# A change to a kernel

A Trainium2 kernel in raw Bass. Each change is traced through the code before it is run; then its result is given, and at the end why.

## The inputs

From the reference program:

~~~python
D_MODEL = 1024
BATCH = 1
SEQ = 1024
DEPTH = 1
N_META = 16
HEAD_DIM = 64
ATTN_HEADS = 8
ATTN_WIDTH = ATTN_HEADS * HEAD_DIM
CONV_WIDTH = D_MODEL - ATTN_WIDTH
CONV_GROUPS = CONV_WIDTH // HEAD_DIM
CONV_K = 3
BLOCK_Q = 128
N_EXPERT_GROUPS = 4
EXPERTS_PER_GROUP = 8
N_EXPERTS = N_EXPERT_GROUPS * EXPERTS_PER_GROUP
TOP_K = 2
D_EXPERT = 512
EXPERT_BLOCK = 128
EPS = 1e-6
MASK_VALUE = -1e30
SPLIT_SIZES = (ATTN_WIDTH, ATTN_WIDTH, ATTN_WIDTH, ATTN_HEADS, CONV_WIDTH, CONV_WIDTH, CONV_WIDTH)
PROJ_COLS = sum(SPLIT_SIZES)
SPLIT_POINTS = tuple(int(p) for p in np.cumsum(SPLIT_SIZES)[:-1])
kernel_name = "hymba_fox_shortconv_hiermoe_block"
_drawn_inputs = setup_inputs
def setup_inputs(seed: int = 0) -> dict:
    key = jax.random.key(seed)
    ks = jax.random.split(key, 20)
    def nrm(k, shape, scale):
        return jax.random.normal(k, shape, jnp.float32) * scale
    return {
        "x": nrm(ks[0], (BATCH, SEQ, D_MODEL), 1.0),
        "meta_tokens": nrm(ks[1], (N_META, D_MODEL), 1.0),
        "norm_mix_g": 1.0 + nrm(ks[2], (DEPTH, D_MODEL), 0.02),
        "w_in": nrm(ks[3], (DEPTH, D_MODEL, PROJ_COLS), D_MODEL ** -0.5),
        "b_forget": jax.random.uniform(ks[4], (DEPTH, ATTN_HEADS), jnp.float32, 1.0, 5.0),
        "q_norm_g": 1.0 + nrm(ks[5], (DEPTH, HEAD_DIM), 0.02),
        "k_norm_g": 1.0 + nrm(ks[6], (DEPTH, HEAD_DIM), 0.02),
        "conv_w": nrm(ks[7], (DEPTH, CONV_K, CONV_WIDTH), CONV_K ** -0.5),
        "attn_out_g": 1.0 + nrm(ks[8], (DEPTH, ATTN_WIDTH), 0.02),
        "conv_out_g": 1.0 + nrm(ks[9], (DEPTH, CONV_WIDTH), 0.02),
        "w_out": nrm(ks[10], (DEPTH, D_MODEL, D_MODEL), D_MODEL ** -0.5),
        "norm_ffn_g": 1.0 + nrm(ks[11], (DEPTH, D_MODEL), 0.02),
        "w_router_group": nrm(ks[12], (DEPTH, D_MODEL, N_EXPERT_GROUPS), D_MODEL ** -0.5),
        "b_router_group": nrm(ks[13], (DEPTH, N_EXPERT_GROUPS), 0.01),
        "w_router_expert": nrm(ks[14], (DEPTH, D_MODEL, N_EXPERTS), D_MODEL ** -0.5),
        "b_router_expert": nrm(ks[15], (DEPTH, N_EXPERTS), 0.01),
        "w_gate": nrm(ks[16], (DEPTH, N_EXPERTS, D_MODEL, D_EXPERT), D_MODEL ** -0.5),
        "w_up": nrm(ks[17], (DEPTH, N_EXPERTS, D_MODEL, D_EXPERT), D_MODEL ** -0.5),
        "w_down": nrm(ks[18], (DEPTH, N_EXPERTS, D_EXPERT, D_MODEL), D_EXPERT ** -0.5),
    }
def setup_inputs(seed=0):
    import zlib
    import numpy as np
    out = dict(_drawn_inputs(seed))
    spreads = {}
    factors = {'q_norm_g': 3.452,
     'k_norm_g': 3.147,
     'attn_out_g': 3.227,
     'conv_out_g': 3.105,
     'norm_ffn_g': 2.898,
     'b_router_group': 6.689,
     'b_router_expert': 5.342}
    for name, (base, spread) in spreads.items():
        noise = np.random.default_rng([zlib.crc32(name.encode()), seed]).standard_normal(out[name].shape)
        drawn = base * np.exp(spread * noise) if base else spread * noise
        out[name] = __import__('jax').numpy.asarray(drawn.astype(out[name].dtype))
    for name, factor in factors.items():
        out[name] = (out[name] * factor).astype(out[name].dtype)
    return out
~~~

## The kernel

This version passes the check below. Parts that the changes do not touch are left out, as marked.

~~~python
import concourse.bass as bass
from concourse import mybir
from contextlib import ExitStack
F32 = mybir.dt.float32
BF16 = mybir.dt.bfloat16
I32 = mybir.dt.int32
U32 = mybir.dt.uint32
F32R = mybir.dt.float32r
ALU = mybir.AluOpType
ACT = mybir.ActivationFunctionType
AX = mybir.AxisListType
P = 128
D = 1024
KT = D // P
T = 1024
NT = T // P
# ... lines 17 to 23 left out
PAIRS = H // 2
UNITS = PAIRS * T // P
BIG = 3e38
NG = 4
NE = 32
# ... lines 29 to 37 left out
FIXED = 2
NOWHERE = 1 << 20
WC = 8 + NE
# ... lines 41 to 51 left out
class Plan:
    def __init__(self, nc, at, end):
        self.nc, self.at, self.end = nc, at, end
    def __call__(self, name, shape, dt=F32):
        n = 1
        for s in shape[1:]:
            n *= s
        size = n * (2 if dt == BF16 else 4)
        t = self.nc.alloc_sbuf_tensor_at(name, list(shape), dt, offset=self.at)
        self.at += -(-size // 32) * 32
        assert self.at <= self.end, (name, self.at, self.end)
# ... lines 63 to 99 stand in the diff
    jobs = []
    for c in range(CT):
# ... lines 102 to 104 left out
    toks = [NT] + list(range(NT))
# ... lines 106 to 136 left out
def build(nc, x, meta, g_mix, w_in, b_forget, gq, gk, conv_w, g_attn, g_conv, w_out, g_ffn,
          w_rg, b_rg, w_re, b_re, w_gate, w_up, w_down, out):
    ctx = ExitStack()
    with ctx:
        def sem(name):
            return ctx.enter_context(nc.semaphore(name))
        top = BASE + 212864
        small = Plan(nc, BASE, BASE + 24000)
# ... lines 145 to 151 left out
        ones64 = small("ones64", [P, P], F32R)
        l2 = small("l2", [P, H, HD])
# ... lines 154 to 159 stand in the diff
        br_b = small("br_b", [P, WC])
        stat = small("stat", [P, 2, H])
        ms = small("ms", [P, 4])
# ... lines 163 to 165 left out
        lgt = small("lgt", [P, WC])
# ... lines 167 to 191 left out
        idxg = small("idxg", [P, 2], I32)
# ... lines 193 to 199 left out
        p.at = x_at + 4 * KT * AW
# ... lines 201 to 210 left out
        p.at = qT_at + 66560
# ... lines 212 to 268 left out
        scol = o_("scol", [1, COLS], I32)
        a_ = Plan(nc, A0, conv_at)
# ... lines 271 to 277 stand in the diff
        wol = a_("wol", [P, CT, D], F32R)
        probs = a_("probs", [P, 2, 2, KEYS])
        metas = a_("metas", [P, H, META])
        metamin = a_("metamin", [P, H])
        pT_odd = a_("pT_odd", [P, 2 * (NT + 1) * P])
        lgc = a_("lgc", [WC, P])
        row_codes = a_("row_codes", [P, NT])
        first_code = a_("first_code", [P, 2, FIXED])
        first_sum = a_("first_sum", [P, FIXED])
        first_rows = a_("first_rows", [P, FIXED], I32)
# ... lines 288 to 314 left out
        rank_hot = oc("rank_hot", [P, 2, P])
# ... lines 316 to 342 left out
        ps = ctx.enter_context(nc.psum_tensor("ps", [P, 8, 512], F32))
        OB = 6
        big = ps[:, :, :].rearrange("p b n -> p (b n)")
        def buf(job, width, rows=P):
# ... lines 347 to 363 left out
        params = sem("params")
# ... lines 365 to 398 left out
        x_used = sem("x_bank_used")
# ... lines 400 to 408 left out
        pt_made = sem("pt_made")
# ... lines 410 to 416 stand in the diff
        rsa_ready = sem("rsa_ready")
# ... lines 418 to 420 left out
        wo_first_in = sem("wo_first_in")
# ... lines 422 to 428 stand in the diff
        gate_ask = sem("gate_ask")
# ... lines 430 to 436 left out
        first_rows_in = sem("first_rows_in")
        routing_operands = sem("routing_operands_ready")
# ... lines 439 to 456 left out
        idx_ready = sem("idx_ready")
# ... lines 458 to 467 left out
        def wait_x_made(eng, job):
            eng.wait_ge(x_made, XTURN[job] + 1)
        def wait_x_used(eng, job):
            eng.wait_ge(x_used, XTURN[job] + 1)
# ... lines 472 to 507 left out
            return t[:, KT // 2 * n:KT // 2 * (n + 1), 0:size]
# ... lines 509 to 515 stand in the diff
        block = ctx.enter_context(nc.Block())
        @block.sync
        def _(sp):
            w_in_k = w_in.rearrange("(k p) c -> p k c", p=P)
            def load_x(n):
                t = toks[n]
                src = meta[:, :] if t == NT else x[P * t:P * (t + 1), :]
                sp.dma_start(xin[0:rows(t), n, :], src).then_inc(x_in[n], 16)
            def load_chunk(u):
                if u in (2, 3, 4):
                    sp.wait_ge(chunk_low, split(u - 2, 1))
                if u > Z0:
                    sp.wait_ge(chunk_low, split(u - 1, 1))
                if u == 0:
                    sp.dma_start(raw_a[:, :, 0:P], w_in_k[:, :, COL_B:COL_B + P]).then_inc(win_in[u], 16)
# ... lines 531 to 537 left out
                else:
                    a, b = chunk_cols(u)
                    sp.dma_start(chunk_raw[u][:, :, 0:b - a], w_in_k[:, :, a:b]).then_inc(win_in[u], 16)
# ... lines 541 to 548 left out
            wait_made(sp, ("V", NT - 1, 0))
            for n in range(2):
                sp.wait_ge(z_out[n], 16 * NT)
            for k in range(CT):
                sp.dma_start(wo[:, k, :], w_out[P * k:P * (k + 1), :]).then_inc(wo_in if k else wo_first_in, 16)
            sp.dma_start(gffn_b[:, :], g_ffn.partition_broadcast(P)).then_inc(wo_in, 16)
            ck_rows = dram_ck.rearrange("(h n) -> h n", h=H)
            for i in range(NT):
                if i < NT - 1:
                    for c in range(PAIRS):
                        sp.wait_ge(scores_taken, 2 * (PAIRS * i + c) + 2)
                        at = META + P * i
                        for h in (2 * c, 2 * c + 1):
                            sp.dma_start(ck(h)[:, at:at + P], ck_rows[h, at:at + P].partition_broadcast(P)
                                         ).then_inc(ck_back[c], 16)
                if i == 0:
                    sp.wait_ge(wol_ready, CT)
# ... lines 566 to 571 stand in the diff
                dst, src, landed = {"g": (wg, w_gate, wg_in), "u": (wu, w_up, wu_in), "d": (wd, w_down, wd_in)}[m]
                sp.dma_start(dst[:, e, :, :], src[e].rearrange("(p k) f -> p k f", p=P)).then_inc(landed[e], 16)
# ... lines 574 to 576 left out
            sp.wait_ge(xg_in[0], 16)
            wait_x_made(sp, ("L", R7))
            for m in "ud":
                first_load(m, 1)
            def load_matrix(m, e, b, s):
                src = {"g": w_gate, "u": w_up, "d": w_down}[m]
                sp.wait_ge(done_with[m][s], b // 2 + counted[m][s])
                sp.dma_start(raw[m][:, s, :, :], src[e].rearrange("o (p k) f -> p (o k) f", p=P)
                             ).then_inc(w_in_sems[m][s], 16)
            sp.wait_ge(route_ready, 1)
            sp.wait_ge(blocks_ready, 1)
# ... lines 588 to 605 left out
            for s in range(2):
                sp.wait_ge(done_with["g"][s], last // 2 + 1)
            sp.wait_ge(h1_out, 16 * NT)
            for t in range(NT):
                sp.dma_start(h1t[:, t, :], dram_h1[P * t:P * (t + 1), :]).then_inc(y_in[t], 16)
            sp.wait_ge(all_out, 1)
            for t in range(NT):
                for dst, src in ((y0, ys[P * t:P * (t + 1), :]),
                                 (y1, ys[T + P * t:T + P * (t + 1), :])):
                    sp.dma_start(dst[:, t, :], src).then_inc(y_in[t], 16)
        @block.gpsimd
        def _(pool):
            count = [0]
            def then(ins):
                count[0] += 1
                ins.then_inc(pool_step, 1)
                pool.wait_ge(pool_step, count[0])
# ... lines 623 to 642 left out
            for k in range(2):
                then(nc.gpsimd.iota(aux[:, k, :], pattern=[[P, NT]], base=T * k, channel_multiplier=1))
# ... lines 645 to 648 left out
            nc.gpsimd.memset(tab[:], NOWHERE).then_inc(consts, 1)
            slow = dict(allow_slow_non_contiguous=True)
            pool.dma_start(wr[:, :, 0:NG], w_rg.rearrange("(k p) c -> p k c", p=P), **slow).then_inc(params, 16)
# ... lines 652 to 657 stand in the diff
            pool.dma_start(bf_b[:, :], b_forget.partition_broadcast(P)).then_inc(params, 16)
            pool.dma_start(gqk_b[:, 0, :], gq.partition_broadcast(P)).then_inc(params, 16)
            pool.dma_start(gqk_b[:, 1, :], gk.partition_broadcast(P)).then_inc(params, 16)
            pool.dma_start(br_b[:, 0:NG], b_rg.partition_broadcast(P)).then_inc(params, 16)
            pool.dma_start(br_b[:, WC - NE:], b_re.partition_broadcast(P)).then_inc(params, 16)
# ... lines 663 to 684 left out
            for n in (1, 0):
# ... lines 686 to 694 left out
                for h in range(H // 2):
                    own = half_ck[:, h, META:].rearrange("p (t k) -> p t k", k=P)
                    nc.gpsimd.tensor_tensor(own, own, maskf[:, :].unsqueeze(1).broadcast_to([P, NT, P]),
                                            ALU.add).then_inc(ck_masked[n], 1)
            pool.wait_ge(slots_clear, 16)
            def place(i):
                pool.wait_ge(slot_ready, i + 1)
                for k in range(2):
                    nc.gpsimd.indirect_dma_start(
                        out=dram_slots[:, :], in_=aux[:, k, i:i + 1], in_offset=None,
                        out_offset=bass.IndirectOffsetOnAxis(ap=sloti[:, k, i:i + 1].bitcast(U32), axis=0),
                        bounds_check=last_slot, oob_is_err=False).then_inc(slots_out, 16)
            last_slot = pool.to_reg(P * TABC - 1)
            dealt_rows = dram_slots.rearrange("(c a k) n -> a c (k n)", c=RUN, a=DEAL)
            for i in range(NT):
                if 0 < i < NT - 1:
                    place(i - 1)
                elif i:
                    pool.wait_ge(slots_out, 16 * 2 * (NT - 2))
                    pool.dma_start(first_rows[:, :], dealt_rows[:, :, 0:FIXED],
                                   allow_slow_non_contiguous=True).then_inc(first_rows_in, 16)
# ... lines 716 to 730 stand in the diff
            nc.gpsimd.iota(expert[:, :], pattern=[[0, 1]], base=0, channel_multiplier=1,
                           allow_small_or_imprecise_dtypes=True).then_inc(codes_ready, 1)
# ... lines 733 to 740 left out
            pool.wait_ge(rows_out, 32 * NT - 16)
            for s in range(2):
                pool.wait_ge(idx_ready, s + 1)
# ... lines 744 to 747 left out
                pool.sem_inc(yb_free, 1)
            pool.sem_inc(yb_free, 1)
            place(NT - 1)
            pool.dma_start(dram_u2[2 * T - P:, :], u2[:, :]).then_inc(rows_out, 16)
            pool.wait_ge(slots_out, 16 * 2 * NT)
            nc.gpsimd.memset(tab[:, TABC:], NOWHERE).then_inc(pool_step, 1)
# ... lines 754 to 758 left out
            pool.wait_ge(rows_out, 32 * NT)
# ... lines 760 to 767 left out
            def gather(b, s, n_idx):
                pool.wait_ge(x_turned, b - 1)
                nc.gpsimd.tensor_copy(idxg[:, s:s + 1], column(b, bcol)).then_inc(idx_ready, 1)
                pool.wait_ge(idx_ready, n_idx)
                pool.sem_inc(pool_pass, 1)
# ... lines 773 to 776 left out
            def scatter(b, s, n_idx):
                nc.gpsimd.tensor_copy(idxs[:, s:s + 1], column(b, scol)).then_inc(idx_ready, 1)
                pool.wait_ge(idx_ready, n_idx)
                pool.wait_ge(y_taken, b + 2)
                pool.sem_inc(pool_pass, 1)
# ... lines 782 to 785 left out
            def free_result(s, n):
                pool.wait_ge(ys_out[s], 16 * n)
                pool.sem_inc(yb_free, 1)
# ... lines 789 to 810 left out
        def _(pe):
            mm = nc.tensor.matmul
# ... lines 813 to 878 left out
            def turn_cum():
# ... lines 880 to 882 left out
                b0 = 3 * side(job)
# ... lines 884 to 921 left out
            def times_v(u, part, parts):
# ... lines 923 to 929 left out
                for j in range(n * part // parts, n * (part + 1) // parts):
                    t = (j - 1) % (NT + 1)
                    for a in range(2):
                        h = 2 * c + a
                        m = a * n + j
                        last = mm(ps[HD * a:HD * (a + 1), OB, P * c:P * (c + 1)], v[:, t, HD * h:HD * (h + 1)],
# ... lines 936 to 941 stand in the diff
                    pe.wait_ge(x_used, x_before(job))
                b0 = x_bank(job)
                if kind == "M":
                    pe.wait_ge(l2_ready, i + 1)
                    for c in range(CT):
                        mm(ps[:, b0, P * c:P * (c + 1)], l2[:, 2 * c:2 * c + 2, :].rearrange("p h d -> p (h d)"),
                           ident[:, :], start=(c == 0), stop=False)
                    pe.wait_ge(asq_ready, i + 1)
                    last = mm(ps[:, b0, :], blockones[:, :], asq[:, :], start=False, stop=True)
                elif kind in ("W0", "W1"):
# ... lines 952 to 955 left out
                    for k in range(CT):
# ... lines 957 to 975 stand in the diff
                elif kind == "MS":
                    for a in range(2):
# ... lines 978 to 980 left out
                        for c in range(PAIRS):
                            last = mm(ps[:, b0, META * (2 * c + a):META * (2 * c + a + 1)],
# ... lines 983 to 986 left out
                elif kind == "G":
                    pe.wait_ge(both_ready, i + 1)
# ... lines 989 to 998 stand in the diff
                    pe.wait_ge(routing_operands, 3)
                    mm(ps[0:NE, b0, 0:3], tris[0:NE, 0:NE], kinds[:, :], start=True, stop=True)
                    last = mm(ps[0:NE, b0, 3:6], ones[0:NE, 0:NE], kinds[:, :], start=True, stop=True)
                else:
                    pe.wait_ge(routing_operands, 4)
                    for n in range(STEPS):
                        last = mm(ps[0:1, b0, 0:COLS], codes[:, n:n + 1], placehot[:, n, :],
                                  start=(n == 0), stop=(n == STEPS - 1))
                last.then_inc(x_made, 1)
            def stream(bank, n):
                for _ in range(n):
                    mm(ps[:, bank, :], ones64[:, :], ones64[:, :].unsqueeze(1).broadcast_to([P, 4, P]),
                       start=True, stop=True)
# ... lines 1012 to 1072 left out
            for u in range(UNITS + 2):
                if u < UNITS:
# ... lines 1075 to 1092 stand in the diff
                if u >= 2:
# ... lines 1094 to 1100 stand in the diff
                extra(kind, i)
            stream(3, 6)
# ... lines 1103 to 1201 left out
        def _(act):
            count = [0]
            A = nc.scalar.activation
            def then(ins):
                count[0] += 1
                ins.then_inc(act_step, 1)
                act.wait_ge(act_step, count[0])
# ... lines 1209 to 1266 left out
            for c in range(CT):
# ... lines 1268 to 1271 left out
                b0 = 3 * side(job)
# ... lines 1273 to 1284 left out
            for n, t in enumerate(toks):
                job, r = ("V", t, 1), rows(t)
                wait_made(act, job)
                b0 = 3 * side(job)
# ... lines 1289 to 1307 left out
            def copy_heads(n):
# ... lines 1309 to 1315 left out
                A(dst, turned_heads(n).rearrange("p (h n) -> p h n", h=HH // 2)[:, :, 0:r],
                  ACT.Copy).then_inc(heads_out, 1)
            for n, job in enumerate(qk):
# ... lines 1319 to 1325 left out
                if n == CT_AT:
# ... lines 1327 to 1331 left out
                    b0 = 3 * side(job)
                    A(ckT[:, META:].rearrange("p (b n) -> p b n", b=2), ps[0:H, b0:b0 + 2, :], ACT.Copy,
                      scale=-1.0).then_inc(ck_turned, 1)
                    A(ckT[:, 0:META], ps[0:H, b0 + 2, 0:META], ACT.Copy, scale=-1.0).then_inc(ck_turned, 1)
                    act.wait_ge(ck_turned, 2)
                    act.sem_inc(used[side(job)], 1)
# ... lines 1338 to 1350 left out
            def evict(u, g):
# ... lines 1352 to 1356 left out
                A(pT[u % 2][:, P * at:P * (at + n)], turn_buf(g, n), ACT.Copy).then_inc(pt_out[0], 1)
# ... lines 1358 to 1363 left out
            def extra(kind, i):
                if kind == "ASQ":
                    act.wait_ge(o_taken, i + 1)
                    if i:
                        wait_x_made(act, ("M", i - 1))
                    A(asq[:, :], ot[:, :], ACT.Square).then_inc(asq_ready, 1)
                elif kind == "ARS":
                    job = ("M", i)
                    wait_x_made(act, job)
# ... lines 1373 to 1379 stand in the diff
                elif kind == "AH":
                    act.wait_ge(aT_ready, i + 1)
                    if i:
                        wait_x_made(act, ("W1", i - 1))
                    A(aTh[:, :, :], aT[:, :, :], ACT.Copy).then_inc(aTh_ready, 1)
                elif kind == "URS":
# ... lines 1386 to 1391 stand in the diff
                    A(gratio[:, :], top8[:, 1, 1:2], ACT.Exp, bias=ngm[:, 1:2]).then_inc(gate_exp, 1)
                else:
                    job = (kind, i)
                    wait_x_made(act, job)
# ... lines 1396 to 1405 stand in the diff
                extras(u, "a")
# ... lines 1407 to 1409 left out
                if u < UNITS:
# ... lines 1411 to 1418 left out
                if 2 <= u < 2 + CT:
                    act.wait_ge(wo_ready, u - 1)
                    A(woh[:, u - 2, :], wo[:, u - 2, :], ACT.Copy).then_inc(woh_ready, 1)
                extras(u, "d")
            def high(m, b, s, after):
# ... lines 1424 to 1427 left out
                for n in range(2):
                    A(flat_half(wh[m][:, :, :], n), flat_half(raw_kf(m, s), n), ACT.Copy).then_inc(w_high[m], 1)
# ... lines 1430 to 1436 left out
            nc.scalar.sem_inc(done_with["d"][1], 1)
            nc.scalar.sem_inc(hid_turned, 1)
            nc.scalar.sem_inc(x_taken, 1)
            nc.scalar.sem_inc(h_taken, 1)
            def high_x(b, s):
                act.wait_ge(x_turned, b + 1)
                A(xh[s][:, :, :].rearrange("p k n -> p (k n)"), big[:, 0:D], ACT.Copy).then_inc(xh_ready, 1)
            def take_x(b):
                act.wait_ge(x_turned, b + 1)
                A(xa[:, :, :].rearrange("p k (a c) -> p (k a) c", a=DEAL),
                  big[:, 0:D].rearrange("p (k a c) -> p (k a) c", k=KT, a=DEAL)[:, :, 0:HALF // DEAL],
                  ACT.Copy).then_inc(x_taken, 1)
# ... lines 1449 to 1456 left out
            def high_hidden(b):
                act.wait_ge(hid_turned, b + 2)
                A(hh[:, :, :].rearrange("p k n -> p (k n)"), ps[:, 4, :], ACT.Copy).then_inc(hh_ready, 1)
            def take_hidden(b):
                act.wait_ge(hid_turned, b + 2)
                A(ha[:, :, :], ps[:, 4, :].rearrange("p (k n) -> p k n", k=FT)[:, :, HALF:],
                  ACT.Copy).then_inc(h_taken, 1)
# ... lines 1464 to 1520 left out
        def _(dve):
            count = [0]
            V = nc.vector
            def then(ins):
                count[0] += 1
                ins.then_inc(dve_step, 1)
                dve.wait_ge(dve_step, count[0])
            def bc(ap, shape):
                return ap.unsqueeze(2).broadcast_to(shape)
# ... lines 1530 to 1561 left out
            dve.wait_ge(consts, 2)
            dve.wait_ge(params, 16 * NPAR)
# ... lines 1564 to 1569 stand in the diff
                                       ALU.mult, ALU.mult).then_inc(conv_done, 1)
            for c in range(CT):
# ... lines 1572 to 1574 left out
                b0 = 3 * side(job)
# ... lines 1576 to 1590 left out
                V.tensor_tensor(y, y, buf(job, T), ALU.mult).then_inc(used[side(job)], 1)
# ... lines 1592 to 1617 left out
            for part in range(2):
                for t in range(NT):
# ... lines 1620 to 1622 left out
                    V.tensor_tensor(zx[:, t, :], zx[:, t, :], ps[:, 3 * side(job), :],
                                    ALU.add).then_inc(used[side(job)], 1)
# ... lines 1625 to 1631 left out
            for n, job in enumerate(qk):
# ... lines 1633 to 1637 left out
                V.tensor_reduce(stat[0:r, n % 2, 0:HH], sq[0:r, :].rearrange("p (h d) -> p h d", h=HH), AX.X,
                                ALU.add).then_inc(ss_ready, 1)
# ... lines 1640 to 1650 left out
                else:
                    dve.sem_inc(kn_ready, 1)
# ... lines 1653 to 1657 left out
            def extra(kind, i):
                if kind == "SQ":
                    dve.wait_ge(probs_ready, 2 * PAIRS * (i + 1))
                    if i:
                        wait_x_made(dve, ("M", i - 1))
# ... lines 1663 to 1669 left out
                elif kind == "A":
                    dve.wait_ge(rsa_ready, i + 1)
                    if i:
                        wait_x_made(dve, ("W1", i - 1))
# ... lines 1674 to 1679 left out
                elif kind in ("W0", "W1"):
# ... lines 1681 to 1683 left out
                    own = h1b[:, 512 * int(kind[1]):512 * (int(kind[1]) + 1)]
                    V.tensor_tensor(own, ps[:, x_bank(job), :], own, ALU.add).then_inc(x_used, 1)
                elif kind == "U2":
# ... lines 1687 to 1710 stand in the diff
                    wait_x_made(dve, job)
                    if i:
                        wait_x_made(dve, ("LT", i - 1))
                    V.tensor_copy(lgc[:, :], ps[0:WC, x_bank(job), 0:P]).then_inc(x_used, 1)
                elif kind == "LT":
                    job = ("LT", i)
# ... lines 1717 to 1723 stand in the diff
                    then(V.max_index(top8i[:, 0, :], top8[:, 0, :], lgt[:, 0:8]))
                    then(V.tensor_copy(gsel[:, :], top8i[:, 0, 0:1]))
                    then(V.tensor_scalar(rk2[:, 0, :], iotag[:, :], gsel[:, :], NEG, ALU.not_equal, ALU.mult))
                    then(V.tensor_tensor(rk2[:, 1, :], lgt[:, WC - NE:], rk2[:, 0, :], ALU.add))
# ... lines 1728 to 1733 left out
                    V.tensor_tensor(prev[:, i + 1, :], prev[:, i, :], both[:, i, :], ALU.add).then_inc(both_ready, 1)
                    V.tensor_scalar(ngm[:, :], top8[:, :, 0], -1.0, None, ALU.mult).then_inc(gate_ask, 1)
                elif kind == "MS":
                    job = ("MS", i)
                    wait_x_made(dve, job)
                    for n in range(2):
# ... lines 1740 to 1746 left out
                        else:
                            mine.then_inc(x_used, 1)
                    wait_x_used(dve, job)
                    then(V.tensor_reduce(metamin[:, :], metas[:, :, :], AX.X, ALU.min))
                elif kind == "G":
                    job = ("G", i)
                    wait_x_made(dve, job)
                    V.tensor_tensor(rk2[:, :, :], one[:, :, :],
                                    ps[:, x_bank(job), 0:NE].unsqueeze(1).broadcast_to([P, 2, NE]),
                                    ALU.mult).then_inc(x_used, 1)
                    wait_x_used(dve, job)
                    then(V.tensor_reduce(rank[:, :], rk2[:, :, :], AX.X, ALU.add))
                elif kind == "CODE":
                    for k in range(2):
                        then(V.tensor_scalar(first_code[:, k, :], iota128[:, 0:FIXED], expid[:, k, i:i + 1],
                                             row_codes[:, i:i + 1], ALU.is_equal, ALU.mult))
                elif kind == "HOT":
                    if i == R6:
                        dve.wait_ge(codes_ready, 2)
                        extra("CODE", i)
# ... lines 1767 to 1787 stand in the diff
                                         lim[:, :].unsqueeze(1).broadcast_to([P, 2, 7]), ALU.is_ge))
                    then(V.tensor_reduce(jblk[:, :], over7[:, :, :], AX.X, ALU.add))
                    then(V.scalar_tensor_tensor(rank[:, :], rank[:, :], float(TABC), expid[:, :, i], ALU.mult, ALU.add))
                    V.scalar_tensor_tensor(sloti[:, :, i], jblk[:, :], float(NE - P * TABC), rank[:, :],
                                           ALU.mult, ALU.add).then_inc(slot_ready, 1)
# ... lines 1793 to 1797 left out
            def take_scores(u, a):
# ... lines 1799 to 1808 left out
                V.tensor_tensor_reduce(out=probs[:, u % 2, a, b:w], in0=big[:, 1024 * a:1024 * a + w - b],
                                       in1=ck(h)[:, b:w], scale=-1.0,
                                       scalar=metamin[:, h:h + 1] if b else BIG, op0=ALU.add, op1=ALU.min,
                                       accum_out=negmax[:, u % 2, a:a + 1]).then_inc(scores_taken, 1)
            def evict(u, g):
                dve.wait_ge(pt_made, turns_before(u, 0) + turns_before(u, 1) + g + 1)
                if u >= 2:
                    dve.wait_ge(pv_done, u - 1)
                n = len(turns(u)[g])
# ... lines 1818 to 1824 stand in the diff
            for u in range(UNITS + 2):
                n = len(turns(u - 1)) if 1 <= u <= UNITS else 0
                extras(u, "a")
                if u < UNITS:
# ... lines 1829 to 1863 left out
            def low_x(b, nth, s):
                dve.wait_ge(xh_ready, nth + 1)
                V.tensor_tensor(xl[s][:, :, :].rearrange("p k n -> p (k n)"), big[:, 0:D],
# ... lines 1867 to 1873 stand in the diff
            extra("HOT", R7)
            job = ("CNT", 0)
            wait_x_made(dve, job)
            V.tensor_copy(cnt[:, :], ps[0:NE, x_bank(job), 0:1]).then_inc(x_used, 1)
            wait_x_used(dve, job)
            extra("FIRST", R7)
# ... lines 1880 to 1883 left out
            V.tensor_tensor(small_one, free_expert[:, :], big_one, ALU.subtract).then_inc(routing_operands, 1)
# ... lines 1885 to 1889 left out
            V.tensor_copy(sums[:, :], ps[0:NE, x_bank(job), 0:6]).then_inc(x_used, 1)
# ... lines 1891 to 1905 left out
            V.tensor_scalar(plan[0:1, 2:3], spare[0:1, :], -2.0, None, ALU.add).then_inc(route_ready, 1)
# ... lines 1907 to 1924 left out
            V.tensor_tensor(placehot[:, :, :], bc(place_p[:, :], [NE, STEPS, COLS]),
                            iota128[0:NE, 0:COLS].unsqueeze(1).broadcast_to([NE, STEPS, COLS]),
                            ALU.is_equal).then_inc(routing_operands, 1)
# ... lines 1928 to 2020 left out
~~~

## The check

Each version is built for the chip and then run in the instruction-level simulator with its race detector on. The run must end, and the outputs must be finite and agree with the reference within bounds. A version can fail by a data race, a semaphore race, a deadlock, NaN or inf, wrong values, a read of memory that it has not written, or a refusal by the build. The simulator fills memory that was never written with NaN and refuses most reads of bytes that still belong to an earlier tile.

## Change 1, to the kernel above

~~~diff
--- before.py
+++ after.py
@@ -63,37 +63,43 @@
         return t
 def first_step(r):
     return PAIRS * r + PAIRS + 2
+PE_EXTRA = {(0, "d"): "M", (1, "c"): "W0", (1, "d"): "W1", (2, "c"): "U0", (2, "d"): "U1",
+            (3, "c"): "L", (3, "d"): "LT", (5, "b"): "G"}
 META_STEP = UNITS - PAIRS - 2
+DVE_EXTRA = {(-1, "d"): "SQ", (0, "a"): "O", (1, "a"): "A", (1, "b"): "AL", (1, "d"): "W0",
+             (2, "a"): "W1", (2, "b"): "U2", (2, "d"): "U0", (3, "a"): "U1", (3, "d"): "L", (4, "a"): "LT",
+             (4, "d"): "RT", (5, "c"): "G", (6, "c"): "GT"}
 FOLLOWS = {"G": "S"}
-PE_EXTRA = {(0, "d"): "M", (1, "d"): "W0", (2, "b"): "W1", (3, "b"): "U0", (3, "d"): "U1",
+ACT_EXTRA = {(0, "b"): "ASQ", (1, "a"): "ARS", (1, "b"): "AH", (2, "a"): "URS", (2, "d"): "U0", (5, "d"): "GE"}
+PE_LATER = {(0, "d"): "M", (1, "d"): "W0", (2, "b"): "W1", (3, "b"): "U0", (3, "d"): "U1",
             (4, "b"): "L", (4, "c"): "LT", (5, "b"): "G"}
-DVE_EXTRA = {(-1, "d"): "SQ", (0, "a"): "O", (1, "a"): "A", (1, "b"): "AL", (1, "d"): "W0",
+DVE_LATER = {(-1, "d"): "SQ", (0, "a"): "O", (1, "a"): "A", (1, "b"): "AL", (1, "d"): "W0",
              (2, "c"): "W1", (3, "a"): "U2", (3, "c"): "U0", (4, "a"): "U1", (4, "b"): "L", (4, "c"): "LT",
              (4, "d"): "RT", (5, "c"): "G", (6, "c"): "GT"}
-ACT_EXTRA = {(0, "b"): "ASQ", (1, "a"): "ARS", (1, "b"): "AH", (2, "d"): "URS", (3, "c"): "U0", (5, "d"): "GE"}
-def extras_at(table, step, place):
-    return [(kind, r) for r in reversed(range(NT)) for (rel, at), kind in table.items()
+ACT_LATER = {(0, "b"): "ASQ", (1, "a"): "ARS", (1, "b"): "AH", (2, "d"): "URS", (3, "c"): "U0", (5, "d"): "GE"}
+def extras_at(tables, step, place):
+    return [(kind, r) for r in reversed(range(NT)) for (rel, at), kind in tables[r >= NT - 2].items()
             if at == place and step == first_step(r) + rel and step < UNITS + 2]
 R7, R6 = NT - 1, NT - 2
-PE_TAIL = [("M", R7), ("L", R6), ("LT", R6), ("W0", R7), ("G", R6), ("W1", R7), ("FIRST", R6), ("U0", R7), ("U1", R7), ("L", R7),
+PE_TAIL = [("M", R7), ("G", R6), ("W0", R7), ("W1", R7), ("U0", R7), ("U1", R7), ("L", R7),
            ("LT", R7), ("G", R7), ("CNT", 0), ("FIRST", R7), ("KIND", 0)]
-DVE_TAIL = [("O", R7), ("U1", R6), ("A", R7), ("L", R6), ("AL", R7), ("LT", R6), ("RT", R6), ("GL", 0), ("W0", R7),
-            ("G", R6), ("W1", R7), ("HOT", R6), ("U2", R7), ("FIRST", R6), ("S", R6), ("GT", R6), ("U0", R7), ("U1", R7), ("GL", 1),
-            ("L", R7), ("LT", R7), ("RT", R7)]
-ACT_TAIL = [("ASQ", R7), ("ARS", R7), ("AH", R7), ("GH", 0), ("GE", R6), ("URS", R7), ("U0", R7)]
-BEFORE_TURNS = {}
-STREAMED = { ("W0", R7): 9, ("FIRST", R6): 8, ("U0", R7): 3, ("L", R7): 3, ("LT", R7): 2, ("G", R7): 10,
+DVE_TAIL = [("O", R7), ("LT", R6), ("RT", R6), ("A", R7), ("AL", R7), ("G", R6), ("HOT", R6), ("S", R6),
+            ("GT", R6), ("W0", R7), ("GL", 0), ("W1", R7), ("U0", R7), ("U1", R7), ("ROWS", R7), ("GL", 1), ("L", R7),
+            ("LT", R7), ("RT", R7)]
+ACT_TAIL = [("ASQ", R7), ("ARS", R7), ("AH", R7), ("GE", R6), ("GH", 0), ("U0", R7), ("URS", R7), ("U2", R7)]
+STREAMED = {("G", R6): 6, ("W0", R7): 6, ("U1", R7): 2, ("L", R7): 2, ("LT", R7): 2, ("G", R7): 10,
             ("FIRST", R7): 3, ("KIND", 0): 6}
-XJOBS = [job for u in range(UNITS + 2) for place in "abcd" for job in extras_at(PE_EXTRA, u, place)]
+XJOBS = [job for u in range(UNITS + 2) for place in "abcd" for job in extras_at((PE_LATER, PE_EXTRA), u, place)]
 XJOBS.insert(XJOBS.index(("M", META_STEP // PAIRS - 1)), ("MS", NT - 1))
 TAIL_FROM = len(XJOBS)
 XJOBS += PE_TAIL + [("PLACE", 0)]
 XTURN = {job: n for n, job in enumerate(XJOBS)}
+OWN_BANK = {("G", R6): 2, ("FIRST", R7): 0}
 def x_bank(job):
-    if job == ("G", R6):
-        return 2
-    n = XTURN[job] - TAIL_FROM - (XTURN[job] > XTURN[("G", R6)])
-    return 5 if n >= 0 and n % 2 == 0 else 7
+    if job in OWN_BANK:
+        return OWN_BANK[job]
+    n = len([other for other in XJOBS[TAIL_FROM:XTURN[job]] if other not in OWN_BANK])
+    return 5 if XTURN[job] >= TAIL_FROM and n % 2 == 0 else 7
 def x_before(job):
     return max([n + 1 for n in range(XTURN[job]) if x_bank(XJOBS[n]) == x_bank(job)], default=0)
 def ring_jobs():
@@ -154,6 +160,7 @@
         wr = small("wr", [P, KT, WC])
         gattnT = small("gattnT", [P, CT])
         gconvT = small("gconvT", [P, CT])
+        gffnT = small("gffnT", [P, KT])
         convwT = small("convwT", [P, 3, CT])
         bf_b = small("bf_b", [P, H])
         gqk_b = small("gqk_b", [P, 2, HD])
@@ -271,7 +278,7 @@
         wo = Plan(nc, A0, conv_at)("wo", [P, CT, D])
         h1b = a_("h1b", [P, D])
         u2 = a_("u2", [P, D])
-        u2T = a_("u2T", [P, KT, P])
+        h1T = a_("h1T", [P, KT, P])
         a_.at = A0 + 4 * CT * D
         gffn_b = a_("gffn_b", [P, D])
         woh = a_("woh", [P, CT, D], F32R)
@@ -410,7 +417,7 @@
         pt_out = [sem("pt_out_even"), sem("pt_out_odd")]
         pv_done = sem("pv_done")
         o_taken = sem("o_taken")
-        u2T_first = sem("first_half_of_u2T")
+        h1T_first = sem("first_half_of_h1T")
         asq_ready = sem("asq_ready")
         exact_ready = sem("exact_ready")
         l2_ready = sem("l2_ready")
@@ -422,7 +429,7 @@
         xr_in = sem("xr_in")
         u2rs_ready = sem("u2rs_ready")
         u2_ready = sem("u2_ready")
-        u2_first_half = sem("first_half_of_last_u2")
+        u2_scaled = sem("last_rows_scaled")
         rows_out = sem("u2_rows_out")
         h1_out = sem("h1_rows_out")
         route_ready = sem("route_ready")
@@ -509,7 +516,7 @@
         def weights(u, s, k, n):
             w = chunk_parts[u][s]
             return w[k // (KT // 2)][:, k % (KT // 2), 0:n] if w is wk_low_0 else w[:, k, 0:n]
-        NPAR = 12
+        NPAR = 13
         def turn_buf(g, n):
             at = (2560 if g % 2 else 2048 + P)
             return big[:, at:at + P * n]
@@ -566,6 +573,7 @@
                 else:
                     sp.wait_ge(h1_out, 16 * i)
                     sp.wait_ge(u2_ready, i)
+                    wait_x_made(sp, ("U1", i - 1))
                 sp.dma_start(h1b[:, :], dram_part[P * i:P * (i + 1), :]).then_inc(xr_in, 16)
             sp.wait_ge(pv_done, UNITS)
             def first_load(m, e):
@@ -652,6 +660,7 @@
             pool.dma_start(wr[:, :, WC - NE:], w_re.rearrange("(k p) c -> p k c", p=P), **slow).then_inc(params, 16)
             pool.dma_start(gattnT[:, :], g_attn.rearrange("(k p) -> p k", p=P), **slow).then_inc(params, 16)
             pool.dma_start(gconvT[:, :], g_conv.rearrange("(k p) -> p k", p=P), **slow).then_inc(params, 16)
+            pool.dma_start(gffnT[:, :], g_ffn.rearrange("(k p) -> p k", p=P), **slow).then_inc(params, 16)
             for n in range(3):
                 pool.dma_start(convwT[:, n, :], conv_w[n].rearrange("(k p) -> p k", p=P),
                                **slow).then_inc(params, 16)
@@ -716,15 +725,19 @@
                     pool.wait_ge(pv_done, UNITS)
                     nc.gpsimd.iota(dealt[:, :].rearrange("p (a c) -> p a c", a=DEAL), pattern=[[1, DEAL], [DEAL, RUN]], base=0,
                                    channel_multiplier=0, allow_small_or_imprecise_dtypes=True).then_inc(codes_ready, 1)
+                    pool.wait_ge(first_rows_in, 16)
+                    place(R6)
                 wait_x_used(pool, ("W1", i))
                 pool.dma_start(dram_h1[P * i:P * (i + 1), :], h1b[:, :]).then_inc(h1_out, 16)
                 if i == 1:
                     nc.gpsimd.iota(row_codes[:, :], pattern=[[P, NT]], base=-NOWHERE, channel_multiplier=1,
                                    allow_small_or_imprecise_dtypes=True).then_inc(codes_ready, 1)
+                if i == R7:
+                    pool.wait_ge(u2_scaled, 1)
+                    nc.gpsimd.tensor_tensor(u2[:, :], u2[:, :], gffn_b[:, :], ALU.mult).then_inc(u2_ready, 1)
                 pool.wait_ge(u2_ready, i + 1)
                 for k in range(2 if i < NT - 1 else 1):
                     pool.dma_start(dram_u2[T * k + P * i:T * k + P * (i + 1), :], u2[:, :]).then_inc(rows_out, 16)
-            place(R6)
             nc.gpsimd.memset(xg[:], 0.0).then_inc(pool_step, 1)
             count[0] += 1
             pool.wait_ge(pool_step, count[0])
@@ -936,6 +949,12 @@
                                   pT[u % 2][:, P * m:P * (m + 1)], start=(j == 0), stop=(j == n - 1))
                 if part == parts - 1:
                     last.then_inc(pv_done, 1)
+            def first_rows_of(i):
+                pe.wait_ge(routing_operands, i - R6 + 1)
+                for k in range(2):
+                    last = mm(ps[:, x_bank(("FIRST", R7)), 0:FIXED], rank_hot[:, k, :], first_code[:, k, :],
+                              start=(i == R6 and k == 0), stop=(i == R7 and k == 1))
+                return last
             def extra(kind, i):
                 job = (kind, i)
                 if x_before(job):
@@ -957,19 +976,17 @@
                         last = three(ps[:, b0, :], [a[:, k, :] for a in (aTh, aTl)],
                                      [w[:, k, 512 * j:512 * (j + 1)] for w in (woh, wol)], k, CT - 1)
                 elif kind in ("U0", "U1"):
-                    stream(b0, BEFORE_TURNS.get(job, 0))
-                    if kind == "U0" and i == R7:
-                        pe.wait_ge(u2_first_half, 1)
-                    else:
-                        pe.wait_ge(u2_ready, i + 1)
+                    wait_x_used(pe, ("W" + kind[1], i))
                     for m in range(KT // 2):
                         k = KT // 2 * int(kind[1]) + m
-                        last = nc.tensor.transpose(ps[:, b0, P * m:P * (m + 1)], u2[:, P * k:P * (k + 1)],
+                        last = nc.tensor.transpose(ps[:, b0, P * m:P * (m + 1)], h1b[:, P * k:P * (k + 1)],
                                                    ident[:, :])
                 elif kind == "L":
+                    if i == R7:
+                        first_rows_of(R6)
                     wait_x_used(pe, ("U1", i))
                     for k in range(KT):
-                        last = mm(ps[0:WC, b0, 0:P], wr[:, k, :], u2T[:, k, :], start=(k == 0), stop=(k == KT - 1))
+                        last = mm(ps[0:WC, b0, 0:P], wr[:, k, :], h1T[:, k, :], start=(k == 0), stop=(k == KT - 1))
                 elif kind == "LT":
                     wait_x_used(pe, ("L", i))
                     last = nc.tensor.transpose(ps[:, b0, 0:WC], lgc[:, :], ident[0:WC, 0:WC])
@@ -989,10 +1006,7 @@
                     mm(ps[:, b0, 0:NE], tris[:, :], both[:, i, :], start=True, stop=False)
                     last = mm(ps[:, b0, 0:NE], ones[:, :], prev[:, i, :], start=False, stop=True)
                 elif kind == "FIRST":
-                    pe.wait_ge(routing_operands, i - R6 + 1)
-                    for k in range(2):
-                        last = mm(ps[:, b0, 0:FIXED], rank_hot[:, k, :], first_code[:, k, :],
-                                  start=(k == 0), stop=(k == 1))
+                    last = first_rows_of(i)
                 elif kind == "CNT":
                     last = mm(ps[0:NE, b0, 0:1], prev[:, NT, :], ones[:, 0:1], start=True, stop=True)
                 elif kind == "KIND":
@@ -1075,18 +1089,18 @@
                     scores(u)
                 if u < first_step(0):
                     stream(7, 3)
-                for kind, i in extras_at(PE_EXTRA, u, "a"):
+                for kind, i in extras_at((PE_LATER, PE_EXTRA), u, "a"):
                     extra(kind, i)
                 n = len(turns(u - 1)) if 1 <= u <= UNITS else 0
                 for g in range(min(2, n)):
                     turn(u - 1, g)
                 if u >= 2:
                     times_v(u - 2, 0, 2)
-                for kind, i in extras_at(PE_EXTRA, u, "b"):
+                for kind, i in extras_at((PE_LATER, PE_EXTRA), u, "b"):
                     extra(kind, i)
                 for g in range(2, min(4, n)):
                     turn(u - 1, g)
-                for kind, i in extras_at(PE_EXTRA, u, "c"):
+                for kind, i in extras_at((PE_LATER, PE_EXTRA), u, "c"):
                     extra(kind, i)
                 if u == META_STEP:
                     extra("MS", NT - 1)
@@ -1094,7 +1108,7 @@
                     times_v(u - 2, 1, 2)
                 for g in range(4, n):
                     turn(u - 1, g)
-                for kind, i in extras_at(PE_EXTRA, u, "d"):
+                for kind, i in extras_at((PE_LATER, PE_EXTRA), u, "d"):
                     extra(kind, i)
             for kind, i in PE_TAIL:
                 stream(3, STREAMED.get((kind, i), 0))
@@ -1373,7 +1387,7 @@
                     if i:
                         act.wait_ge(aT_ready, i)
                     if i == R7:
-                        wait_x_used(act, ("U1", R6))
+                        wait_x_used(act, ("LT", R6))
                     A(rsa[:, :], ps[:, x_bank(job), :], ACT.Ln).then_inc(x_used, 1)
                     wait_x_used(act, job)
                     A(rsa[:, :], rsa[:, :], ACT.Exp, scale=-0.5).then_inc(rsa_ready, 1)
@@ -1386,6 +1400,10 @@
                     wait_x_used(act, ("W1", i))
                     then(A(u2sq[:, :], h1b[:, :], ACT.Square, accum_out=ms[:, 2:3]))
                     inv_root(ms[:, 2:3], ms[:, 2:3], 1.0 / D).then_inc(u2rs_ready, 1)
+                elif kind == "U2":
+                    act.wait_ge(u2rs_ready, i + 1)
+                    act.wait_ge(rows_out, 32 * i)
+                    A(u2[:, :], h1b[:, :], ACT.Copy, scale=ms[:, 2:3]).then_inc(u2_scaled, 1)
                 elif kind == "GE":
                     act.wait_ge(gate_ask, i + 1)
                     A(gex[:, :], lgt[:, 0:NG], ACT.Exp, bias=ngm[:, 0:1], accum_out=gsum[:, :])
@@ -1396,10 +1414,10 @@
                     if i:
                         wait_x_made(act, ("L", i - 1))
                     ks = slice(KT // 2 * int(kind[1]), KT // 2 * (int(kind[1]) + 1))
-                    A(u2T[:, ks, :].rearrange("p k n -> p (k n)"), ps[:, x_bank(job), :],
-                      ACT.Copy).then_inc(u2T_first, 1)
+                    A(h1T[:, ks, :].rearrange("p k n -> p (k n)"), ps[:, x_bank(job), :],
+                      ACT.Copy).then_inc(h1T_first, 1)
             def extras(u, place):
-                for kind, i in extras_at(ACT_EXTRA, u, place):
+                for kind, i in extras_at((ACT_LATER, ACT_EXTRA), u, place):
                     extra(kind, i)
             for u in range(UNITS + 2):
                 n = len(turns(u - 1)) if 1 <= u <= UNITS else 0
@@ -1564,6 +1582,7 @@
             dve.wait_ge(exact_ready, 1)
             then(V.tensor_scalar(gqk_b[:, 0, :], gqk_b[:, 0, :], HD ** -0.5, None, ALU.mult))
             then(V.tensor_tensor(gqk_b[:, 0, :], gqk_b[:, 0, :], gqk_b[:, 1, :], ALU.mult))
+            then(V.tensor_tensor(wr[:, :, :], wr[:, :, :], bc(gffnT[:, :], list(wr.shape)), ALU.mult))
             def conv_norm(c):
                 dve.wait_ge(rsb_ready, c + 1)
                 V.scalar_tensor_tensor(conv[:, c, :], conv[:, c, :], gconvT[:, c:c + 1], rsb[:, :],
@@ -1687,24 +1706,17 @@
                     dve.wait_ge(u2rs_ready, i + 1)
                     if i:
                         dve.wait_ge(rows_out, 32 * i)
-                        wait_x_made(dve, ("U1", i - 1))
-                    if i < R7:
-                        V.scalar_tensor_tensor(u2[:, :], h1b[:, :], ms[:, 2:3], gffn_b[:, :], ALU.mult,
-                                               ALU.mult).then_inc(u2_ready, 1)
-                    else:
-                        V.scalar_tensor_tensor(u2[:, 0:D // 2], h1b[:, 0:D // 2], ms[:, 2:3], gffn_b[:, 0:D // 2],
-                                               ALU.mult, ALU.mult).then_inc(u2_first_half, 1)
-                        V.scalar_tensor_tensor(u2[:, D // 2:], h1b[:, D // 2:], ms[:, 2:3], gffn_b[:, D // 2:],
-                                               ALU.mult, ALU.mult).then_inc(u2_ready, 1)
+                    V.scalar_tensor_tensor(u2[:, :], h1b[:, :], ms[:, 2:3], gffn_b[:, :], ALU.mult,
+                                           ALU.mult).then_inc(u2_ready, 1)
                 elif kind == "U0":
-                    dve.wait_ge(u2T_first, i + 1)
+                    dve.wait_ge(h1T_first, i + 1)
                     dve.sem_inc(x_used, 1)
                 elif kind == "U1":
                     job = (kind, i)
                     wait_x_made(dve, job)
                     if i:
                         wait_x_made(dve, ("L", i - 1))
-                    V.tensor_copy(u2T[:, KT // 2:, :].rearrange("p k n -> p (k n)"),
+                    V.tensor_copy(h1T[:, KT // 2:, :].rearrange("p k n -> p (k n)"),
                                   ps[:, x_bank(job), :]).then_inc(x_used, 1)
                 elif kind == "L":
                     job = ("L", i)
@@ -1717,7 +1729,9 @@
                     wait_x_made(dve, job)
                     if i:
                         dve.wait_ge(gate_exp, i)
-                    V.tensor_tensor(lgt[:, :], ps[:, x_bank(job), 0:WC], br_b[:, :], ALU.add).then_inc(x_used, 1)
+                    dve.wait_ge(u2rs_ready, i + 1)
+                    V.scalar_tensor_tensor(lgt[:, :], ps[:, x_bank(job), 0:WC], ms[:, 2:3], br_b[:, :], ALU.mult,
+                                           ALU.add).then_inc(x_used, 1)
                 elif kind == "RT":
                     wait_x_used(dve, ("LT", i))
                     then(V.max(top8[:, 0, :], lgt[:, 0:8]))
@@ -1767,21 +1781,17 @@
                     then(V.tensor_scalar(rank_hot[:, 0, :], dealt[:, :], rank[:, 0:1], None, ALU.is_equal))
                     V.tensor_scalar(rank_hot[:, 1, :], dealt[:, :], rank[:, 1:2], None,
                                     ALU.is_equal).then_inc(routing_operands, 1)
+                elif kind == "ROWS":
+                    dve.wait_ge(first_rows_in, 16)
+                    then(V.tensor_scalar(first_rows[:, :], first_rows[:, :], NOWHERE + T - 1, None, ALU.bitwise_and))
+                    then(V.tensor_copy(first_sum[:, :], first_rows[:, :]))
                 elif kind == "FIRST":
                     job = ("FIRST", i)
-                    if i == R6:
-                        dve.wait_ge(first_rows_in, 16)
-                        then(V.tensor_scalar(first_rows[:, :], first_rows[:, :], NOWHERE + T - 1, None, ALU.bitwise_and))
-                        then(V.tensor_copy(first_sum[:, :], first_rows[:, :]))
                     wait_x_made(dve, job)
-                    if i == R6:
-                        V.tensor_tensor(first_sum[:, :], ps[:, x_bank(job), 0:FIXED], first_sum[:, :],
-                                        ALU.add).then_inc(x_used, 1)
-                    else:
-                        V.tensor_tensor(idxg[:, :], ps[:, x_bank(job), 0:FIXED], first_sum[:, :],
-                                        ALU.add).then_inc(idx_ready, 2)
-                        dve.wait_ge(idx_ready, 2)
-                        dve.sem_inc(x_used, 1)
+                    V.tensor_tensor(idxg[:, :], ps[:, x_bank(job), 0:FIXED], first_sum[:, :],
+                                    ALU.add).then_inc(idx_ready, 2)
+                    dve.wait_ge(idx_ready, 2)
+                    dve.sem_inc(x_used, 1)
                     wait_x_used(dve, job)
                 elif kind == "S":
                     then(V.tensor_tensor(over7[:, :, :], bc(rank[:, :], [P, 2, 7]),
@@ -1818,7 +1828,7 @@
                 at = sum(len(b) for b in turns(u)[:g])
                 V.tensor_copy(pT[u % 2][:, P * at:P * (at + n)], turn_buf(g, n)).then_inc(pt_out[1], 1)
             def extras(u, place):
-                for kind, i in extras_at(DVE_EXTRA, u, place):
+                for kind, i in extras_at((DVE_LATER, DVE_EXTRA), u, place):
                     extra(kind, i)
                     if kind in FOLLOWS:
                         extra(FOLLOWS[kind], i)
@@ -1867,7 +1877,7 @@
                                 xh[s][:, :, :].rearrange("p k n -> p (k n)").bitcast(F32),
                                 ALU.subtract).then_inc(x_taken, 1)
             dve.wait_ge(codes_ready, 6)
-            wait_x_made(dve, ("FIRST", R6))
+            wait_x_made(dve, ("L", R7))
             extra("CODE", R7)
             then(V.tensor_scalar(free_expert[:, :], expert[:, :], float(FIXED), None, ALU.is_ge))
             extra("G", R7)
~~~

### Trace

1. The diff in order.
   - Tables: early tables for rows 6 and 7, `*_LATER` for rows 0 to 5; tails reordered; `STREAMED` changed; `x_bank` gives ("G",6) bank 2 and ("FIRST",7) bank 0; the ("FIRST",6) job goes.
   - `gffnT` is added (32 bytes per partition), with one more parameter DMA and `NPAR` 13.
   - `u2T` becomes `h1T`, same shape; `u2T_first` becomes `h1T_first`; `u2_first_half` becomes `u2_scaled`.
   - SP waits for U1 of row i-1 before reloading `h1b`.
   - Pool runs `place(R6)` earlier and multiplies the last `u2` by `gffn_b`.
   - PE transposes `h1b`, and L of row 7 also issues the row-6 FIRST matmuls.
   - ACT gains "U2"; ARS of row 7 waits on ("LT",6).
   - DVE scales `wr`, applies `ms[:, 2:3]` in LT, and gets "ROWS"; CODE for row 7 waits on ("L",7).

2. Which steps do the rows get? `PAIRS` = 4 and `UNITS` = 32, so `first_step(r)` = 4r+6 and the steps run 0 to 33. `tables[r >= NT - 2]` takes the second table for rows 6 and 7.
   - Row 0: PE M 6d, W0 7d, W1 8b, U0 9b, U1 9d, L 10b, LT 10c, G 11b.
   - Row 5: M 26d through LT 30c, G 31b.
   - Row 6: M 30d, W0 31c, W1 31d, U0 32c, U1 32d, L 33c, LT 33d; G would be step 35, and `PE_TAIL` lists it.
   - DVE row 6 ends with L at 33d; its LT, RT, G, HOT, S and GT are in the tail. ACT row 6 lacks only GE, also in its tail. Row 7 has only SQ at 33d, with the rest in tails or in the later calls. No job is lost or doubled.

3. Banks. Tail numbering without the own-bank jobs: M 0, W0 1, W1 2, U0 3, U1 4, L 5, LT 6, G 7, CNT 8, KIND 9, PLACE 10. Even numbers take bank 5, odd ones bank 7. Jobs before the tail get an empty slice but fail the `>= TAIL_FROM` test, so they take bank 7. `x_before` follows the same function.

4. Can `x_used` be raised out of job order? DVE raises all but M, which ACT raises in ARS.
   - Row 6: M shares bank 7, so PE waits for LT of row 5 to be used before making it. DVE's "A" at 31a waits `rsa_ready` before G5 at 31c. The order LT5, M6, G5, W0_6 holds.
   - Row 7: M is in bank 5, so PE does not wait for LT6. `wait_x_used(act, ("LT", R6))` supplies that order, and A of row 7 waits for ARS before DVE raises G6. DVE then goes W0, W1, U0, U1, L, LT, as `XJOBS` does.
   - U0 is raised by DVE only after `h1T_first` reaches i+1. The counts stay unambiguous.

5. Does the early row-6 chain lock up? PE 31c W0 needs AL at 31b, after AH at ACT 31b, after A at 31a, after ARS at ACT 31a, after M at 30d. DVE W1 at 32a needs PE 31d. ACT URS at 32a needs that W1; DVE U2 at 32b needs URS. PE U0 at 32c needs W0 used at DVE 31d. ACT U0 at 32d precedes DVE's 32d increment, which PE U1 needs. DVE U1 33a, PE L 33c, DVE L 33d, PE LT 33d follow. Each wait points backwards, evictions included.

6. The tail: DVE O7 feeds M7; LT6 needs PE LT 33d and `u2rs_ready` 7. RT6 gives `both_ready` 7 for PE G6 and `gate_ask` 7. ACT ARS7 waits LT6; A7, AH7, AL7 follow. GE6 comes after AH7, and GT6 after AL7, so no cycle forms. HOT6 needs `codes_ready` 2: row codes at i = 1, then `dealt` at i = 7, which Pool issues before the new `place(R6)`. S6 raises `slot_ready` to 7 with no Pool wait behind `place(R6)`. It closes.

7. `place(R6)` writes `dram_slots` while `first_rows` is read from it? Pool first waits `first_rows_in` 16, the full DMA count; the Trainium skill's DMA page says only the full increment means the data has landed. The earlier wait 16*2*6 counts places 0 to 5, those issued for i = 1 to 6.

8. `h1b` lifetime. PE U0 waits W0 used and reads columns 0 to 511; U1 waits W1 and reads 512 to 1023. The refill waits `h1_out` 16*i, `u2_ready` i (after URS and U2), and U1 made. That SP wait ends at step 4i+5d, before iteration i+1's `ck` reloads are needed by units from 4i+8. No stall cycle.

9. `h1T`: ACT and DVE both wait L of row i-1 made before overwriting; L waits U1 used, which counts U0 as well. `lgc` keeps its LT guard.

10. New late read of `ms[:, 2:3]` in LT: can URS of row i overwrite it while LT of row i-1 reads? URS waits `("W1", i)` used, whose count includes LT i-1 (LT5 is 30c and W1_6 is 31d; LT6 precedes the tail). LT itself waits `u2rs_ready` i+1. Closed. For row 7, PE L does not need URS; ACT goes U0, URS, then LT7 on DVE.

11. Router arithmetic: `wr` rows are `(k p)`, `gffnT` likewise, and `bc` gives [128, 8, 40]. The logits become rs·Σ h1·g·w + b, the same function. DVE waits `params` at 16*13; the twelve old DMAs are two `wr`, two gains, three `conv_w`, `b_forget`, two norms and two biases, plus one. The initialisation of columns 4 to 7 of `wr` is left out; L already reads all 40 columns. PE reads `wr` long after DVE's completed `then`.

12. Row-7 `u2`: ACT waits `u2rs_ready` 8 and `rows_out` 224 = 14 DMAs of rows 0 to 6, then writes; Pool waits `u2_scaled`, multiplies in place in SBUF, raises `u2_ready` to 8, waits it and stores. ACT's scale is a [128,1] pointer, which the Trainium skill's ScalarE page allows; Pool touches no PSUM. A second writer of `u2_ready` cannot mix counts, since 7 must come first.

13. Could SP's weight loads overwrite `gffn_b` now that it is read after L7 may be made? The printed pair `sp.wait_ge(xg_in[0], 16)` and `wait_x_made(sp, ("L", R7))` precedes the second up/down loads. Pool's printed `wait_ge(rows_out, 32 * NT - 16)` follows its multiply and precedes the first gathers' `idx_ready` waits; the gather issue and the loads at 574 to 576 are left out, as is the layout. Nothing printed shows an overlap.

14. Split accumulation in bank 0: L7 issues row 6 with start on its first matmul, after `routing_operands` 1; FIRST adds row 7 after 2, with stop. Between them PE writes banks 7, 5, 7, 5 and streams bank 3. By the PSUM page of the Trainium skill, `first_mm` clears only its own bank, so bank 0's sum survives. Bank 0's scores were taken by DVE before HOT6. The later `big[:, 0:D]` turns follow a gather that needs `idx_ready`, raised by the read.

15. `first_code` and `rank_hot` reuse: DVE waits L7 made; matmuls complete in order by the TensorE page, so the row-6 reads are over before CODE and HOT of row 7. ROWS masks and converts `first_rows` after `first_rows_in`, before FIRST adds it. `rank_hot` is written earlier than before; what shares its bytes is left out.

16. No fault follows from the printed lines. The riskiest access is the bank-0 accumulation kept open from L7 to FIRST, closed by `start=(i == R6 and k == 0)` together with `OWN_BANK`, and by the wait on ("L", R7). The residue is hidden aliasing around `gffn_b` and `rank_hot`. The forecast is a pass.

Verdict before the run: it passes the check (chance of passing: 80 in 100).

### Result

The version failed with a semaphore race.

~~~text
SemaphoreRace: DVE (I-8969) increments semaphore 163:x_bank_used from 60 to 61 and is not ordered after Pool (I-774)'s wait for it >= 60, which can be met by DVE (I-8967) (incremented it to 60) and also by this update: on hardware the wait may pass after either.
~~~

## Trying a fix

Before the tail there are 48 + 7 + 1 = 56 jobs; M, G of row 6, W0 and W1 follow, so Pool's `wait_x_used(pool, ("W1", i))` for row 7 waits for 60. DVE I-8967, W1's add, raises to 60; I-8969 is U0's `dve.sem_inc(x_used, 1)`, to 61. That sequencer instruction does not wait for the add. Its `h1T_first` wait leads back through ACT U0 and PE U0 only to W0, 59, because the change made PE wait for W0. Rows 0 to 6 have DVE "U2" between, whose `u2rs_ready` proves W1; row 7 lost it, and ACT U0 now precedes URS. U0's increment needs W1's count first. Waiting there on DVE covers Pool, ACT URS and PE U1 (also 60) and keeps U0's early transpose.

~~~diff
--- before.py
+++ after.py
@@ -1711,4 +1711,5 @@
                 elif kind == "U0":
                     dve.wait_ge(h1T_first, i + 1)
+                    wait_x_used(dve, ("W1", i))
                     dve.sem_inc(x_used, 1)
                 elif kind == "U1":
~~~

DVE's own wait for W1's count orders the increment to 61 after the increment to 60, so no waiter for 60 can be met by it. The add stands earlier in DVE's program, so no deadlock arises, and no count changes. FIRST's `sem_inc` already follows its `idx_ready` wait. What remains is a fault that the first hid: left-out aliases of `gffn_b`, `rank_hot` or bank 0, which weigh moderately. Chance of passing: 80 in 100.

The patched version passed the check.

The pass confirms that a wait for W1's count ahead of U0's bare increment removes the reported race and that no other fault then shows in the simulator; the patched version was not run on a chip. The patch cures the fault. For rows 0 to 6 the wait adds nothing to `u2rs_ready`. Making PE's U0 wait for W1 would also serve, but would give up the early transpose.

## Why change 1 failed

The rule comes from the message: a wait must not be meetable by either of two increments that nothing orders. Before the change, U2 stood between them in `DVE_TAIL`, and its `u2rs_ready` wait depended on ACT's URS, which waits for W1.

On hardware the output could be wrong (not run): the PSUM page of the Trainium skill says semaphore operations run on the sequencer and may fire while an engine instruction is in flight, so Pool could store `h1b` before W1's add lands.

The trace in hindsight. Step 4 went wrong. It asked the right question, then closed with "U0 is raised by DVE only after `h1T_first` reaches i+1. The counts stay unambiguous." It treated DVE's program order as the order of its increments and never asked what `h1T_first` depends on.

The printed code showed the gap: the new `DVE_TAIL` puts `("U0", R7)` straight after `("W1", R7)`, and `dve.sem_inc` is attached to no engine instruction, unlike the add's `then_inc`. U0's own wait could already be met while `("GL", 0)`, whose body is left out, still stands ahead of W1's add.

Steps 8 and 10 lean on the same count: for row 7 the waits in "U1 waits W1" and "URS waits `("W1", i)` used" could pass before W1's add had landed; the patched version closes both. Step 10's own point holds either way, because the count of 60 includes LT of row 6 whichever increment comes last. Step 8 also gives 4i+5d for the SP wait throughout; for i = 7 it is 32d, from the early table. Step 16's pass falls with step 4.

To carry over. When a change removes the job between an engine's completion-attached increment and its bare `sem_inc` on the same counter, check that the bare increment is still ordered after the first has landed, or after every wait that the first is meant to meet. Program order on that engine gives neither.
